# Filler matmuls on the tensor engine during the routing phase between the last attention tile and the first expert

A Trainium2 kernel in raw Bass, reviewed for correctness before it was run.

## The reference

~~~python
import math
import jax, jax.numpy as jnp
from jax import lax
import numpy as np
D_MODEL = 1024
BATCH = 1
SEQ = 512
DEPTH = 1
GRID_W = 64
HEAD_DIM = 64
ATTN_WIDTH = D_MODEL // 2
N_ATTN_HEADS = ATTN_WIDTH // HEAD_DIM
N_KV_HEADS = N_ATTN_HEADS // 4
KV_WIDTH = N_KV_HEADS * HEAD_DIM
SSM_WIDTH = D_MODEL // 2
SSM_HEAD_DIM = 64
SSM_HEADS = SSM_WIDTH // SSM_HEAD_DIM
SSM_GROUPS = 2
SSM_STATE = 128
SSM_CHUNK = 128
CONV_K = 5
XBC_WIDTH = SSM_WIDTH + 2 * SSM_GROUPS * SSM_STATE
D_MIX = ATTN_WIDTH + SSM_WIDTH
IN_SPLITS = (ATTN_WIDTH,
             ATTN_WIDTH + KV_WIDTH,
             ATTN_WIDTH + 2 * KV_WIDTH,
             ATTN_WIDTH + 2 * KV_WIDTH + SSM_WIDTH,
             ATTN_WIDTH + 2 * KV_WIDTH + SSM_WIDTH + XBC_WIDTH)
IN_WIDTH = IN_SPLITS[-1] + 2 * SSM_HEADS
Q_BLOCK = 128
ROPE_THETA = 10000.0
ROPE_AXIS_DIM = HEAD_DIM // 2
N_EXPERTS = 32
TOP_K = 4
D_EXPERT = D_MODEL
SWIGLU_LIMIT = 7.0
SWIGLU_ALPHA = 1.702
MOE_BLOCK = 128
EPS = 1e-6
kernel_name = "hymba_ssd_axial_gqa_moe_encoder"
def rms_norm(x, gain):
    xf = x.astype(jnp.float32)
    y = xf * lax.rsqrt(jnp.mean(xf * xf, axis=-1, keepdims=True) + EPS)
    return (y * gain.astype(jnp.float32)).astype(x.dtype)
def axial_rope_tables(seq_len):
    rows = seq_len // GRID_W
    row = jnp.repeat(jnp.arange(rows, dtype=jnp.float32), GRID_W)
    col = jnp.tile(jnp.arange(GRID_W, dtype=jnp.float32), rows)
    inv_freq = ROPE_THETA ** (-jnp.arange(0, ROPE_AXIS_DIM, 2, dtype=jnp.float32) / ROPE_AXIS_DIM)
    ang_r = row[:, None] * inv_freq
    ang_c = col[:, None] * inv_freq
    return jnp.cos(ang_r), jnp.sin(ang_r), jnp.cos(ang_c), jnp.sin(ang_c)
def rope_1d(x, cos, sin):
    x1, x2 = jnp.split(x, 2, axis=-1)
    c = cos[:, None, :].astype(x.dtype)
    s = sin[:, None, :].astype(x.dtype)
    return jnp.concatenate([x1 * c - x2 * s, x2 * c + x1 * s], axis=-1)
def axial_rope(x, tables):
    cr, sr, cc, sc = tables
    return jnp.concatenate([rope_1d(x[..., :ROPE_AXIS_DIM], cr, sr),
                            rope_1d(x[..., ROPE_AXIS_DIM:], cc, sc)], axis=-1)
def block_attention(q, k, v):
    b, l, h, d = q.shape
    g = h // N_KV_HEADS
    nb = l // Q_BLOCK
    scale = 1.0 / math.sqrt(d)
    qb = q.reshape(b, nb, Q_BLOCK, N_KV_HEADS, g, d).transpose(1, 0, 2, 3, 4, 5)
    def one_block(qi):
        s = jnp.einsum('bqkgd,bskd->bkgqs', qi, k).astype(jnp.float32) * scale
        p = jax.nn.softmax(s, axis=-1).astype(v.dtype)
        return jnp.einsum('bkgqs,bskd->bqkgd', p, v)
    o = lax.map(one_block, qb)
    return o.transpose(1, 0, 2, 3, 4, 5).reshape(b, l, h * d)
def ssd_chunked(x, dt, a, bm, cm):
    b, l, h, p = x.shape
    n = bm.shape[-1]
    c = l // SSM_CHUNK
    x = x.reshape(b, c, SSM_CHUNK, h, p)
    dt = dt.reshape(b, c, SSM_CHUNK, h)
    bm = bm.reshape(b, c, SSM_CHUNK, h, n)
    cm = cm.reshape(b, c, SSM_CHUNK, h, n)
    a_cum = jnp.cumsum(jnp.moveaxis(dt * a, 2, -1), axis=-1)
    xdt = x * dt[..., None]
    seg = a_cum[..., :, None] - a_cum[..., None, :]
    tri = jnp.tril(jnp.ones((SSM_CHUNK, SSM_CHUNK), dtype=bool))
    decay = jnp.exp(jnp.where(tri, seg, -jnp.inf))
    cb = jnp.einsum('bcqhn,bcshn->bchqs', cm, bm)
    y_diag = jnp.einsum('bchqs,bcshp->bcqhp', cb * decay, xdt)
    decay_to_end = jnp.exp(a_cum[..., -1:] - a_cum)
    states = jnp.einsum('bcshn,bchs,bcshp->bchpn', bm, decay_to_end, xdt)
    chunk_decay = jnp.exp(a_cum[..., -1])
    def step(carry, inp):
        st, dec = inp
        return carry * dec[..., None, None] + st, carry
    init = jnp.zeros((b, h, p, n), jnp.float32)
    _, prev = lax.scan(step, init, (jnp.moveaxis(states, 1, 0), jnp.moveaxis(chunk_decay, 1, 0)))
    prev = jnp.moveaxis(prev, 0, 1)
    y_off = jnp.einsum('bcqhn,bchpn,bchq->bcqhp', cm, prev, jnp.exp(a_cum))
    return (y_diag + y_off).reshape(b, l, h, p)
def ssm_branch(z, xbc, dt_raw, conv_w, conv_b, dt_bias, a_log, d_skip, norm_gain):
    b, l, _ = xbc.shape
    f32 = jnp.float32
    xbc = lax.conv_general_dilated(xbc, conv_w[:, None, :].astype(xbc.dtype), window_strides=(1,),
                                   padding=[(CONV_K // 2, CONV_K // 2)],
                                   dimension_numbers=('NWC', 'WIO', 'NWC'),
                                   feature_group_count=XBC_WIDTH) + conv_b
    xbc = jax.nn.silu(xbc)
    xs, bm, cm = jnp.split(xbc, [SSM_WIDTH, SSM_WIDTH + SSM_GROUPS * SSM_STATE], axis=-1)
    rep = SSM_HEADS // SSM_GROUPS
    xs = xs.reshape(b, l, SSM_HEADS, SSM_HEAD_DIM).astype(f32)
    bm = jnp.repeat(bm.reshape(b, l, SSM_GROUPS, SSM_STATE).astype(f32), rep, axis=2)
    cm = jnp.repeat(cm.reshape(b, l, SSM_GROUPS, SSM_STATE).astype(f32), rep, axis=2)
    dt = jax.nn.softplus(dt_raw.astype(f32).reshape(b, l, 2, SSM_HEADS) + dt_bias.astype(f32))
    a = -jnp.exp(a_log.astype(f32))
    y_fwd = ssd_chunked(xs, dt[:, :, 0], a[0], bm, cm)
    flip = lambda t: jnp.flip(t, axis=1)
    y_bwd = flip(ssd_chunked(flip(xs), flip(dt[:, :, 1]), a[1], flip(bm), flip(cm)))
    y = y_fwd + y_bwd + xs * d_skip.astype(f32)[:, None]
    y = y.reshape(b, l, SSM_WIDTH) * jax.nn.silu(z.astype(f32))
    y = rms_norm(y.reshape(b, l, SSM_GROUPS, SSM_WIDTH // SSM_GROUPS),
                 norm_gain.reshape(SSM_GROUPS, SSM_WIDTH // SSM_GROUPS))
    return y.reshape(b, l, SSM_WIDTH).astype(z.dtype)
def moe_ffn(h, w_router, b_router, w_gate, b_gate, w_up, b_up, w_down, b_down):
    b, l, d = h.shape
    t = h.reshape(-1, d)
    n_tok = t.shape[0]
    logits = (t @ w_router + b_router).astype(jnp.float32)
    top_val, top_idx = lax.top_k(logits, TOP_K)
    top_w = jax.nn.softmax(top_val, axis=-1)
    n_assign = n_tok * TOP_K
    flat_e = top_idx.reshape(-1)
    flat_tok = jnp.repeat(jnp.arange(n_tok, dtype=jnp.int32), TOP_K)
    flat_w = top_w.reshape(-1)
    counts = jnp.bincount(flat_e, length=N_EXPERTS)
    padded = (counts + MOE_BLOCK - 1) // MOE_BLOCK * MOE_BLOCK
    pad_end = jnp.cumsum(padded)
    pad_start = pad_end - padded
    start = jnp.cumsum(counts) - counts
    order = jnp.argsort(flat_e)
    sorted_e = flat_e[order]
    dest = pad_start[sorted_e] + jnp.arange(n_assign) - start[sorted_e]
    n_rows = n_assign + N_EXPERTS * MOE_BLOCK
    row_tok = jnp.zeros((n_rows,), jnp.int32).at[dest].set(flat_tok[order])
    row_w = jnp.zeros((n_rows,), jnp.float32).at[dest].set(flat_w[order])
    n_blocks = n_rows // MOE_BLOCK
    block_e = jnp.minimum(jnp.searchsorted(pad_end, jnp.arange(n_blocks) * MOE_BLOCK, side='right'),
                          N_EXPERTS - 1)
    xs = t[row_tok].reshape(n_blocks, MOE_BLOCK, d)
    def expert_block(args):
        xb, e = args
        g = xb @ w_gate[e] + b_gate[e]
        u = xb @ w_up[e] + b_up[e]
        g = jnp.minimum(g, SWIGLU_LIMIT)
        u = jnp.clip(u, -SWIGLU_LIMIT, SWIGLU_LIMIT)
        act = g * jax.nn.sigmoid(SWIGLU_ALPHA * g) * (u + 1.0)
        return act @ w_down[e] + b_down[e]
    ys = lax.map(expert_block, (xs, block_e)).reshape(n_rows, d)
    out = jnp.zeros_like(t).at[row_tok].add(ys * row_w[:, None].astype(t.dtype))
    return out.reshape(b, l, d)
def setup_inputs(seed: int = 0) -> dict:
    key = jax.random.key(seed)
    ks = jax.random.split(key, 24)
    f32 = jnp.float32
    nrm = lambda k, shape, s: jax.random.normal(k, shape, f32) * s
    gain = lambda k, shape: 1.0 + 0.02 * jax.random.normal(k, shape, f32)
    dt0 = jnp.exp(jax.random.uniform(ks[7], (DEPTH, 2, SSM_HEADS), f32) * (math.log(0.1) - math.log(0.001)) + math.log(0.001))
    return {
        "x": nrm(ks[0], (BATCH, SEQ, D_MODEL), 1.0),
        "norm_mix": gain(ks[1], (DEPTH, D_MODEL)),
        "w_in": nrm(ks[2], (DEPTH, D_MODEL, IN_WIDTH), D_MODEL ** -0.5),
        "q_norm": gain(ks[3], (DEPTH, HEAD_DIM)),
        "k_norm": gain(ks[4], (DEPTH, HEAD_DIM)),
        "conv_w": nrm(ks[5], (DEPTH, CONV_K, XBC_WIDTH), CONV_K ** -0.5),
        "conv_b": nrm(ks[6], (DEPTH, XBC_WIDTH), 0.02),
        "dt_bias": dt0 + jnp.log(-jnp.expm1(-dt0)),
        "a_log": jnp.log(jax.random.uniform(ks[8], (DEPTH, 2, SSM_HEADS), f32, 1.0, 16.0)),
        "d_skip": gain(ks[9], (DEPTH, SSM_HEADS)),
        "ssm_norm": gain(ks[10], (DEPTH, SSM_WIDTH)),
        "attn_norm": gain(ks[11], (DEPTH, ATTN_WIDTH)),
        "w_out": nrm(ks[12], (DEPTH, D_MIX, D_MODEL), D_MIX ** -0.5),
        "norm_ffn": gain(ks[13], (DEPTH, D_MODEL)),
        "w_router": nrm(ks[14], (DEPTH, D_MODEL, N_EXPERTS), D_MODEL ** -0.5),
        "b_router": nrm(ks[15], (DEPTH, N_EXPERTS), 0.01),
        "w_gate": nrm(ks[16], (DEPTH, N_EXPERTS, D_MODEL, D_EXPERT), D_MODEL ** -0.5),
        "b_gate": nrm(ks[17], (DEPTH, N_EXPERTS, D_EXPERT), 0.01),
        "w_up": nrm(ks[18], (DEPTH, N_EXPERTS, D_MODEL, D_EXPERT), D_MODEL ** -0.5),
        "b_up": nrm(ks[19], (DEPTH, N_EXPERTS, D_EXPERT), 0.01),
        "w_down": nrm(ks[20], (DEPTH, N_EXPERTS, D_EXPERT, D_MODEL), D_EXPERT ** -0.5),
        "b_down": nrm(ks[21], (DEPTH, N_EXPERTS, D_MODEL), 0.01),
    }
def reference(x, norm_mix, w_in, q_norm, k_norm, conv_w, conv_b, dt_bias, a_log, d_skip,
              ssm_norm, attn_norm, w_out, norm_ffn, w_router, b_router, w_gate, b_gate,
              w_up, b_up, w_down, b_down):
    b, l, _ = x.shape
    rope = axial_rope_tables(l)
    for i in range(DEPTH):
        hn = rms_norm(x, norm_mix[i])
        proj = hn @ w_in[i]
        q, k, v, z, xbc, dt_raw = jnp.split(proj, IN_SPLITS, axis=-1)
        q = axial_rope(rms_norm(q.reshape(b, l, N_ATTN_HEADS, HEAD_DIM), q_norm[i]), rope)
        k = axial_rope(rms_norm(k.reshape(b, l, N_KV_HEADS, HEAD_DIM), k_norm[i]), rope)
        v = v.reshape(b, l, N_KV_HEADS, HEAD_DIM)
        attn = rms_norm(block_attention(q, k, v), attn_norm[i])
        ssm = ssm_branch(z, xbc, dt_raw, conv_w[i], conv_b[i], dt_bias[i], a_log[i],
                         d_skip[i], ssm_norm[i])
        x = x + jnp.concatenate([attn, ssm], axis=-1) @ w_out[i]
        x = x + moe_ffn(rms_norm(x, norm_ffn[i]), w_router[i], b_router[i], w_gate[i], b_gate[i],
                        w_up[i], b_up[i], w_down[i], b_down[i])
    return x
_drawn_inputs = setup_inputs
def setup_inputs(seed=0):
    import zlib
    import numpy as np
    out = dict(_drawn_inputs(seed))
    spreads = {}
    factors = {'d_skip': 13.317, 'b_router': 2.782, 'b_gate': 8.0, 'b_up': 24.381, 'b_down': 8.0}
    for name, (base, spread) in spreads.items():
        noise = np.random.default_rng([zlib.crc32(name.encode()), seed]).standard_normal(out[name].shape)
        drawn = base * np.exp(spread * noise) if base else spread * noise
        out[name] = __import__('jax').numpy.asarray(drawn.astype(out[name].dtype))
    for name, factor in factors.items():
        out[name] = (out[name] * factor).astype(out[name].dtype)
    return out
~~~

## The kernel before

This version passed the check below.

Parts that the change does not touch are left out, as marked.

~~~python
import concourse.bass as bass
from concourse import mybir
from collections import namedtuple
from contextlib import ExitStack
import numpy as np
F32 = mybir.dt.float32
F32R = mybir.dt.float32r
I32 = mybir.dt.int32
U32 = mybir.dt.uint32
ALU = mybir.AluOpType
ACT = mybir.ActivationFunctionType
AX = mybir.AxisListType
P = 128
SEQ, DM = 512, 1024
NT = SEQ // P
KT = DM // P
HD = 64
NH, NKV = 8, 2
SH, SG, SN = 8, 2, 128
HPG = SH // SG
AW = NH * HD
KVW = NKV * HD
SW = SH * HD
GW = SW // SG
XBC = SW + 2 * SG * SN
CONV = 5
# ... lines 27 to 29 left out
INW = DT0 + 2 * SH
CT = XBC // P
NE, TOPK = 32, 4
DE = DM
EPS = 1e-6
LIMIT, ALPHA = 7.0, 1.702
GRID_W = 64
IW = 52
KP = 2
PIECES = KT // KP
NRING = 17
SLOT = 4096
NQ = 4
QW = DM // NQ
TOK = 32
PAIR, HW = 2 * TOK, 2 * QW
MAX_GROUPS = 4
MAX_OVER = NE + SEQ * TOPK // P
GROUP = 16
FAR = 8192.0
RANK_GROUPS = [3, 3] + [5] * 2 + [4] * 3 + [3] * 7 + [2] * 15 + [1] * 3
FIXED = 2
PACE = 2.65
# ... lines 53 to 61 left out
RANK_AT = positions()
GROUPS_AT = [RANK_GROUPS[r] for r in RANK_AT]
# ... lines 64 to 72 left out
VISITS, AT = visits()
NV = len(VISITS)
OVER_TABLE = ("o", None, 0)
# ... lines 76 to 108 left out
TURNING = turning_uses()
UNITS = product_units()
STREAM = weight_stream()
SETS = 3
RING_AT = (0, 1, 12, 13, 16, 4, 5, 6, 2, 7, 8, 14, 15, 10, 11, 3, 9)
OVER_USES = [("d", 0), ("r", 0), ("x", 0), ("x", 1), ("a", 0), ("a", 1)]
C_LE, C_GE, C_GT, C_LT, C_ID, C_ONE, C_SLOT = (n * P for n in range(7))
C_REP = 7 * P
C_R64 = C_REP + P
C_RSP = C_R64 + P
C_GM = C_RSP + P
C_EPS = C_GM + 2 + MAX_GROUPS
C_ROW = C_EPS + 1
C_Q4 = C_ROW + 1
C_QB = C_Q4 + 1
C_H2 = C_QB + 1
C_HB = C_H2 + 1
C_RK = C_HB + 1
C_CAP = C_RK + 1
C_KCOL = C_CAP + 1
C_IOTA = C_KCOL + 1
C_FAR = C_IOTA + NE
C_TOK = C_FAR + MAX_GROUPS
C_FOLD = C_TOK + NT
C_COS = C_FOLD + 2 * SH
C_SIN = C_COS + NT * HD
C_END = C_SIN + NT * HD
BLOCK_AT = (0, 2, 1, 3)
NCOL = 8 + 8 + CONV * CT + 4 + 4 + 8
PAR = NCOL + 2 * SH + 2 * SH + SH + NE + 2 * HD
# ... lines 139 to 226 left out
CHANNELS = (6, 7, 4, 5, 0, 1, 2, 3)
NPAIR = NT * NH // 2
PT, PV = 2, 3
YO, TS, OS = 2, 6, 8
RS, OP, TH, LG = 5, 8, 9, 10
STEPS = LG + 4 * (NT - 1) + 2
# ... lines 233 to 235 left out
def hybrid_layer(nc, d, out, hn):
    ctx = ExitStack()
    with ctx:
        def sem(name):
            return ctx.enter_context(nc.semaphore(name))
        big = ctx.enter_context(nc.sbuf_tensor("ring", [P, 8 * SLOT], F32))
        ring, rows = big[:, 0:6 * SLOT], big[:, 6 * SLOT:8 * SLOT]
        REST = 20440
        rest = ctx.enter_context(nc.sbuf_tensor("rest", [P, REST], F32))
# ... lines 245 to 249 left out
        def cut(ap, *sizes):
            names = "abcd"[:len(sizes)]
            return ap.rearrange(f"p ({' '.join(names)}) -> p {' '.join(names)}", **dict(zip(names, sizes)))
        const = take(C_END)
        c_le, c_ge, c_gt, c_lt, ident, ones, slot_rank = (const[:, n * P:(n + 1) * P] for n in range(7))
        cos_t = cut(const[:, C_COS:C_SIN], NT, HD)
        sin_t = cut(const[:, C_SIN:C_END], NT, HD)
        eps_c, row_c, tok_c = const[:, C_EPS:C_EPS + 1], const[:, C_ROW:C_ROW + 1], const[:, C_TOK:C_FOLD]
        one_c = ones[:, 0:1]
        fold_c = const[:, C_FOLD:C_COS]
        rep_c, rep64_c, repsp_c = (const[:, n:n + P] for n in (C_REP, C_R64, C_RSP))
        gm_c = const[:, C_GM:C_EPS]
        iota, far_c = const[:, C_IOTA:C_IOTA + NE], const[:, C_FAR:C_TOK]
        q4_c, qb_c, rk_c, cap_c, kcol_c = (const[:, n:n + 1] for n in (C_Q4, C_QB, C_RK, C_CAP, C_KCOL))
        h2_c, hb_c = const[:, C_H2:C_H2 + 1], const[:, C_HB:C_HB + 1]
        gains = take((NH + NKV) * HD)
        kT_w = take(NKV * SEQ)
# ... lines 267 to 302 left out
        QKW = (NH + NKV) * HD
# ... lines 304 to 342 left out
        bias_x, hT_x = xpad_w[:, 0:3 * QW], xpad_w[:, 3 * QW:4 * QW]
        onehot = const[:, 0:NT * P]
        slots = [big[:, n * KP * DE:(n + 1) * KP * DE] for n in range(16)] + [xs_w]
        pieces = [cut(slots[n], KP, DE) for n in RING_AT]
# ... lines 347 to 370 left out
        pair = [ctx.enter_context(nc.psum_tensor(f"pair{n}", [P, 1024], F32)) for n in range(4)]
        bank = [pair[n // 2][:, n % 2 * 512:n % 2 * 512 + 512] for n in range(8)]
        RINGB = 7
        order = units()
# ... lines 375 to 378 left out
        def wait_full(eng, u):
            turn, b = where[u]
            eng.wait_ge(psum_full[b], turn + 1)
            return bank[b]
        def freed(ins, u):
            ins.then_inc(psum_free[where[u][1]], 1)
# ... lines 385 to 404 left out
        s_nb = sem("row_max")
        s_of, s_ofree = sem("attn_full"), sem("attn_taken")
        s_ys, s_yn = sem("ssd_rows"), sem("ssd_rstd")
        s_an, s_sq = sem("attn_rstd"), sem("attn_squares")
# ... lines 409 to 444 left out
        WEIGHTS = ("w_gate", "w_up", "w_down")
        def piece_source(m, e, r):
            return d[WEIGHTS[m]][0, e].rearrange("(r p k) n -> r p k n", p=P, k=KP)[r]
        BIASES = ("b_gate", "b_up", "b_down")
# ... lines 449 to 491 left out
        def turn_bank(b):
            return bank[7 - b]
        def wait_turned(eng, use):
            turn, b = use
# ... lines 496 to 539 left out
        def overflow(eng, body):
            count = over_count(eng)
            with eng.Fori(0, MAX_OVER // GROUP) as group:
                with eng.If(group * GROUP < count):
                    with eng.Fori(0, GROUP) as n:
                        q = group * GROUP + n
                        with eng.If(q < count):
                            body(q)
        block = ctx.enter_context(nc.Block(no_gpsimd_drain=True))
        @block.sync
        def _(sp):
# ... lines 551 to 557 left out
            for k in range(KT):
                sp.dma_start(hTm[:, k, :], xT_d[k]).then_inc(s_xT[k], 16)
                sp.dma_start(w_in[:, k, XBC0:INW], w_in_d[:, k, XBC0:INW]).then_inc(s_wx[k], 16)
            sp.dma_start(const, d["const"]).then_inc(s_const, 16)
            for t in range(NT):
                sp.dma_start(xsb[:, t, :], x_d[t]).then_inc(s_x[t], 16)
# ... lines 564 to 737 left out
        def _(act):
# ... lines 739 to 746 left out
            LN_AND_EXP = "natural_log_exp_and_others"
# ... lines 748 to 836 left out
            for s in range(STEPS):
# ... lines 838 to 853 left out
                if (i := turn_at(s, RS, 4)) is not None:
                    if i:
                        act.wait_ge(s_ofree, i)
                    copy_out(f"rs{i}", rsT)
                if (i := turn_at(s, RS + 2, 4)) is not None:
                    act.wait_ge(s_ofree, i + 1)
                    nc.scalar.activation(sqT, mixaT[i % 2].rearrange("p a b -> p (a b)"), ACT.Square).then_inc(s_sq, 1)
                if (i := turn_at(s, YO + 2, 3)) is not None:
# ... lines 862 to 945 left out
        def _(dve):
# ... lines 947 to 1137 left out
            for s in range(STEPS):
                if (i := turn_at(s, RS + 2, 4)) is not None:
                    wait_taken(dve, f"rs{i}")
                    dve.wait_ge(s_of, 4 * i + 4)
                    if i >= 2:
                        wait_full(dve, f"op{i - 2}b")
                    tt(mixaT[i % 2], cut(bank[7][:, :], NH // 2, P), cut(rsT, NH // 2, P)).then_inc(s_ofree, 1)
                if (i := turn_at(s, TS, 3)) is not None:
                    dve.wait_ge(s_yn, i + 1)
# ... lines 1147 to 1156 left out
                if (t := turn_at(s, OP + 1, 4)) is not None:
# ... lines 1158 to 1164 left out
                    dve.wait_ge(s_an, t + 1)
                    add_rows("op", t, True)
                if s < NPAIR:
                    if s >= 2:
# ... lines 1169 to 1339 left out
            for m in range(1, NT):
                link(v.scalar_tensor_tensor(out=nch, in0=over_e, scalar=float(m * P), in1=nch, op0=ALU.is_gt, op1=ALU.add))
            link(v.tensor_tensor_scan(out=cume, data0=ones[:, 0:NE], data1=nch, initial=0.0, op0=ALU.mult, op1=ALU.add))
            v.tensor_copy(over_n.bitcast(I32), cume[:, NE - 1:NE])
            link(tt(cums, cume, nch, ALU.subtract))
# ... lines 1345 to 1393 left out
            LINKS = 2
# ... lines 1395 to 1419 left out
        def _(pe):
            T = nc.tensor
            def begin(u):
                turn, b = where[u]
                if turn:
                    pe.wait_ge(psum_free[b], turn)
                return bank[b]
            def end(ins, u):
                ins.then_inc(psum_full[where[u][1]], 1)
# ... lines 1429 to 1438 left out
            for k in range(KT):
                if k == KT - 1:
                    pe.wait_ge(s_rd, NT)
                    ps = begin("rb")
                    end(T.matmul(ps[:, :], ones, rdiag.rearrange("p a b -> p (a b)"), start=True, stop=True), "rb")
                pe.wait_ge(s_xg, k + 1)
                pe.wait_ge(s_wx[k], 16)
# ... lines 1446 to 1455 left out
            for n, ch in enumerate(CHANNELS[4:]):
# ... lines 1457 to 1460 left out
                if n == 0:
                    wait_taken(pe, "dt")
                    ps = begin("dtr")
                    for t in range(NT):
                        last = T.matmul(ps[:, t * 16:(t + 1) * 16], dtT[:, t * P:(t + 1) * P], fold_c,
                                        start=True, stop=True)
                    end(last, "dtr")
            def project(u, t, a, b, src=None, w=None):
# ... lines 1469 to 1479 left out
            def decays(c):
# ... lines 1481 to 1483 left out
                for g in range(SG):
                    last = T.matmul(ps[:, g * P:(g + 1) * P], xc[:, 4 + g, c * P:(c + 1) * P],
                                    xc[:, 6 + g, c * P:(c + 1) * P], start=True, stop=True)
                end(last, f"cb{c}")
                for di, beyond in (("f", c_gt), ("b", c_lt)):
                    for g in range(SG):
                        u, k = f"sg{c}{di}{g}", k_seg[0]
                        pe.wait_ge(s_sm, k + 1)
                        ps = begin(u)
                        end(T.matmul(ps[:, :], beyond, sm[k % 2].rearrange("p a b -> p (a b)"), start=True, stop=True), u)
                        k_seg[0] += 1
            pe.wait_ge(s_win[1], 16)
# ... lines 1496 to 1501 left out
            for n, (m, r) in enumerate(((c_le, f), (c_ge, b), (c_gt, f), (c_lt, b))):
                T.matmul(ps[:, :, n * 8:n * 8 + 8], m, r, start=True, stop=True)
            end(T.matmul(ps[:, :, 32:48], ones, da, start=True, stop=True), "cs")
            heads(0)
            pe.wait_ge(s_xc, CT)
# ... lines 1507 to 1522 left out
            for c in range(NT):
# ... lines 1524 to 1526 left out
                pe.wait_ge(s_g, 4 * c + 4)
                ps = begin(f"yd{c}")
                xdtf, xdtb, xwf, xwb = xd[c % 2]
                for h in range(SH):
                    g, hh = divmod(h, HPG)
                    o = slice(h * HD, (h + 1) * HD)
                    T.matmul(ps[:, o], gdec[c % 2][g][:, hh, :], xdtf[:, o], start=True, stop=False)
                    last = T.matmul(ps[:, o], gdec[c % 2][2 + g][:, hh, :], xdtb[:, o], start=False, stop=True)
                end(last, f"yd{c}")
                for name, w, has in (("sf", xwf, c < NT - 1), ("sb", xwb, c > 0)):
                    if has:
                        ps = begin(f"{name}{c}")
                        for g in range(SG):
                            last = T.matmul(ps[:, g * GW:(g + 1) * GW], brows[:, c, g * SN:(g + 1) * SN],
                                            w[:, g * GW:(g + 1) * GW], start=True, stop=True)
                        end(last, f"{name}{c}")
            def attend(p):
                i, j = divmod(p, 4)
                if i and j == 0:
                    pe.wait_ge(s_ofree, i)
                for h in range(2):
                    wait_taken(pe, f"p{p}{'ab'[h]}")
                kv = 2 * j // (NH // NKV)
                for kt in range(NT):
                    for h in range(2):
                        last = T.matmul(bank[7][h * HD:(h + 1) * HD, j * P:(j + 1) * P], vs[:, kt, kv * HD:(kv + 1) * HD],
                                        probsT[p % 2 * 2 + h][:, kt, :], start=(kt == 0), stop=(kt == NT - 1))
                last.then_inc(s_of, 1)
            def out_half(u, src, w, h, between=None):
                ps = begin(u)
                for k in range(KT // 2):
                    if between and k in between:
                        between[k]()
                    last = T.matmul(ps[:, :], src[:, k, :], w[:, k, h * 512:h * 512 + 512],
                                    start=(k == 0), stop=(k == KT // 2 - 1))
                end(last, u)
            def attn_squares(t):
                pe.wait_ge(s_sqs, t + 1)
                ps = bank[where[f"an{t}"][1]]
                end(T.matmul(ps[:, 0:1], sqT[:, 0:P], one_c, start=True, stop=True), f"an{t}")
            def before_last_tile():
                pe.wait_ge(s_cnt, NT - 1)
                ps = begin("cue")
                for t in range(NT - 1):
                    for k in range(t + 1):
                        last = T.matmul(ps[:, t * NE:(t + 1) * NE], ones if k < t else c_lt, msk[:, k, :],
                                        start=(k == 0), stop=(k == t))
                end(last, "cue")
            for t in range(NT):
                wait_taken(pe, f"tk{t}")
            for s in range(STEPS):
                if s < NPAIR:
                    i, j = divmod(s, 4)
                    pss = [begin(f"s{s}{h}") for h in "ab"]
                    for h in range(2):
                        r = slice(h * HD, (h + 1) * HD)
                        end(T.matmul(pss[h][:, :], qT[r, j, i * P:(i + 1) * P], kT[r, 2 * j // (NH // NKV), :],
                                     start=True, stop=True), f"s{s}{'ab'[h]}")
                if 0 <= s - PT < NPAIR:
                    n = s - PT
                    for h in range(2):
                        wait_taken(pe, f"s{n}{'ab'[h]}")
                        transposes(f"p{n}{'ab'[h]}", [probs[n % 2 * 2 + h][:, k * P:(k + 1) * P] for k in range(NT)])
                if (i := turn_at(s, RS, 4)) is not None:
                    pe.wait_ge(s_rs, i + 1)
                    transposes(f"rs{i}", [rsq[:, n * P:(n + 1) * P] for n in range(NH // 2)])
                if 0 <= s - PV < NPAIR:
                    attend(s - PV)
                if (i := turn_at(s, TS, 3)) is not None:
                    pe.wait_ge(s_mixs, i + 1)
                    transposes(f"ts{i}", [mixs[i % 2][:, n * P:(n + 1) * P] for n in range(4)])
                if (c := turn_at(s, YO, 3)) is not None:
                    pe.wait_ge(s_prev, 1)
                    for name, prev, has in (("yf", prevf, c > 0), ("yb", prevb, c < NT - 1)):
                        if has:
                            ps = begin(f"{name}{c}")
                            for g in range(SG):
                                last = T.matmul(ps[:, g * GW:(g + 1) * GW], xc[:, 6 + g, c * P:(c + 1) * P],
                                                prev[c][:, g * GW:(g + 1) * GW], start=True, stop=True)
                            end(last, f"{name}{c}")
                if (t := turn_at(s, OS, 3)) is not None:
                    wait_taken(pe, f"ts{t}")
                    pe.wait_ge(s_wos, 16)
                    for h in range(2):
                        out_half(f"os{t}{'ab'[h]}", mixsT[t % 2], w_out_s, h)
                if (t := turn_at(s, OP, 4)) is not None:
                    pe.wait_ge(s_ofree, t + 1)
                    pe.wait_ge(s_wog, KT // 2)
                    begin(f"an{t}")
                    out_half(f"op{t}a", mixaT[t % 2], w_out_a, 0, {3: lambda: attn_squares(t)})
                    if t == NT - 1:
                        before_last_tile()
                    out_half(f"op{t}b", mixaT[t % 2], w_out_a, 1)
                if (t := turn_at(s, TH, 4)) is not None:
                    for h in range(2):
                        wait_taken(pe, f"op{t}{'ab'[h]}")
                        transposes(f"th{t}{'ab'[h]}", [x1[:, t, n * P:(n + 1) * P] for n in range(4 * h, 4 * h + 4)])
                if (t := turn_at(s, LG, 4)) is not None:
                    wait_taken(pe, f"th{t}a")
                    pe.wait_ge(s_wrg, 1)
                    ps = begin(f"lg{t}")
                    for k in range(KT):
                        if k == KT // 2:
                            wait_taken(pe, f"th{t}b")
                        last = T.matmul(ps[:, 0:NE], hrT[:, k, :], wr[:, k, :], start=(k == 0), stop=(k == KT - 1))
                    end(last, f"lg{t}")
            def turning(use):
                turn, b = use
                at_least(pe, s_tfree[b], turn)
                return turn_bank(b)
            def turned(ins, use):
                ins.then_inc(s_tfull[use[1]], 1)
            def dispatch(vi):
                pe.wait_ge(s_oh, vi.n + 1)
                use = vi.turns["d", 0]
                ps = turning(use)
                c = spread(vi)
                buf = cut((onehot_x if vi.off else onehot)[:, 0:NT * c], NT, c)
                for t in range(NT):
                    last = T.matmul(ps[0:c, 0:2], buf[:, t, :], pay[vi.b][:, t, :], start=(t == 0), stop=(t == NT - 1))
                turned(last, use)
            def replicate(vi):
                wait_turn_taken(pe, vi.turns["d", 0])
                use = vi.turns["r", 0]
                ps = turning(use)
                c = spread(vi)
                p, n = pairs(vi), pairs(vi) + singles(vi)
                for a, b, copies in ((0, p, repsp_c if vi.G == 2 else rep64_c), (p, n, rep_c)):
                    if a < b:
                        last = T.matmul(ps[:, 2 * a:2 * b], copies[0:c, :],
                                        dmask[vi.b][0:c, a:b, :].rearrange("p a b -> p (a b)"), start=True, stop=True)
                turned(last, use)
            def kp_rows(ap, blocks):
                return ap.rearrange("p (r i k) -> p r i k", r=blocks, k=KP)
            def turn_rows(vi):
                pe.wait_ge(s_gath[vi.b], 16 * (vi.gathers + 1))
                c = turned_width(vi)
                for h in range(2):
                    use = vi.turns["x", h]
                    ps = turning(use)
                    for k in range(4):
                        r, kk = divmod(4 * h + k, KP)
                        last = T.transpose(ps[:, k * c:(k + 1) * c], kp_rows(hrow[vi.b][0:c, :], PIECES)[:, r, :, kk],
                                           ident[0:c, 0:c])
                    turned(last, use)
            def turn_act(vi):
                pe.wait_ge(s_act_, vi.n + 1)
                for h in range(last_part(vi) + 1):
                    use = vi.turns["a", h]
                    ps = turning(use)
                    rows = kp_rows(ub_b[vi.b][:, 0:vi.G * QW], vi.G)
                    for n in range(min(2, vi.G - 2 * h) * KP):
                        g, kk = divmod(n, KP)
                        last = T.transpose(ps[:, n * P:(n + 1) * P], rows[:, 2 * h + g, :, kk], ident)
                    turned(last, use)
            def product(vi, m, piece, first, last_visit, hooks=None):
                turn, n = vi.units[m]
                at_least(pe, s_ufree[n], turn)
                ps = pair[n]
                c = vi.G * TOK
                if m < 2:
                    for h in range(2):
                        wait_turn_taken(pe, vi.turns["x", h])
                    xT = cut(turned_rows(vi)[:, 0:KT * c], KT, c)
                else:
                    for h in range(last_part(vi) + 1):
                        wait_turn_taken(pe, vi.turns["a", h])
                    aT = [cut(aT_b[vi.b][:, col:col + w], 4, 2, PAIR) if w == HW else
                          cut(aT_b[vi.b][:, col:col + w], 2, NQ, TOK) for _, col, w in part_columns(vi)]
                for r in range(PIECES):
                    pturn, slot = piece(m, r)
                    if first:
                        pe.wait_ge(s_raw[slot], 16 * (pturn + 1))
                    for kk in range(KP):
                        k = r * KP + kk
                        if hooks and k in hooks:
                            hooks[k]()
                        for n_, col, w in part_columns(vi):
                            t0, tn = col * TOK // QW, w * TOK // QW
                            if m < 2:
                                x = xT[:, k, t0:t0 + tn]
                            else:
                                x = aT[n_][:, r % 2 * KP + kk, r // 2, :] if w == HW else aT[n_][:, kk, r, :]
                            for q in range(DM // w):
                                last = T.matmul(ps[q * tn:(q + 1) * tn, col:col + w], x,
                                                pieces[slot][:, kk, q * w:(q + 1) * w],
                                                start=(k == 0 and col % 512 == 0), stop=(k == KT - 1),
                                                skip_group_check=True)
                    if last_visit and r < PIECES - 1:
                        last.then_inc(s_used[slot], 1)
                last.then_inc(s_ufull[n], 1)
                return slot
            def stage(j, m, hooks=None):
                last_slot = None
                for n, vi in enumerate(visit_at[j]):
                    product(vi, m, lambda m, r: at_piece[m, j, r], n == 0, n == len(visit_at[j]) - 1,
                            hooks if n == 0 else None)
            def each(fn, vs_):
                for vi in vs_:
                    fn(vi)
            ps = begin("cum")
            for t in range(NT - 1):
                T.matmul(ps[:, 0:NE], ones, msk[:, t, :], start=(t == 0), stop=False)
            pe.wait_ge(s_cnt, NT)
            end(T.matmul(ps[:, 0:NE], c_lt, msk[:, NT - 1, :], start=False, stop=True), "cum")
            pe.wait_ge(s_ofree, NT)
            (v0,), (v1,) = visit_at[0], visit_at[1]
            dispatch(v0)
            ps = begin("cnt")
            for t in range(NT):
                last = T.matmul(ps[:, 0:NE], ones, msk[:, t, :], start=(t == 0), stop=(t == NT - 1))
            end(last, "cnt")
            ps = begin("cnc")
            for t in range(NT):
                last = T.matmul(ps[0:NE, 0:1], msk[:, t, :], one_c, start=(t == 0), stop=(t == NT - 1))
            end(last, "cnc")
            pe.wait_ge(s_key, 1)
            ps = begin("rnk")
            end(T.matmul(ps[:, 0:NE], ones[0:NE, :], less[0:NE, :], start=True, stop=True), "rnk")
            pe.wait_ge(s_prm, 1)
            ps = begin("prm")
            T.matmul(ps[:, 0:NE], ones[0:NE, :], prow[0:NE, :], start=True, stop=True)
            end(T.matmul(ps[:, NE:2 * NE], ones[0:NE, :], capped[0:NE, :], start=True, stop=True), "prm")
            for b in range(RINGB):
                turns = sum(1 for _, bb in where.values() if bb == b)
                pe.wait_ge(psum_free[b], turns)
            turn_rows(v0)
            def over_table():
                pe.wait_ge(s_ovf, 1)
                use = at_turn[OVER_TABLE]
                ps = turning(use)
                turned(T.matmul(ps[:, 0:2 * IW], ones, rhs2.rearrange("p a b -> p (a b)"), start=True, stop=True), use)
            for j in range(NE + 1):
                if j < NE:
                    during_gate, during_up = {}, {}
                    if j:
                        during_gate[1] = lambda: each(turn_act, visit_at[j - 1])
                    else:
                        during_gate[1] = lambda: replicate(v0)
                        during_gate[2] = lambda: dispatch(v1)
                        during_gate[3] = lambda: replicate(v1)
                        during_up[1] = over_table
                    if j + 2 < NE:
                        during_gate[5] = lambda: each(dispatch, visit_at[j + 2])
                        during_up[6] = lambda: each(replicate, visit_at[j + 2])
                    if j + 1 < NE:
                        during_up[3] = lambda: each(turn_rows, visit_at[j + 1])
                    stage(j, 0, during_gate)
                    stage(j, 1, during_up)
                else:
                    each(turn_act, visit_at[j - 1])
                if j:
                    stage(j - 1, 2)
            pe.wait_ge(s_over, 1)
            def over_steps(q):
                vi = over_visit(q)
                dispatch(vi)
                replicate(vi)
                turn_rows(vi)
                for m in range(3):
                    if m == 2:
                        turn_act(vi)
                    product(vi, m, lambda m, r: over_piece(q, m * PIECES + r), True, True)
            overflow(pe, over_steps)
INPUTS = ["x", "w_in", "w_out", "norm_ffn", "w_router", "w_gate", "b_gate", "w_up", "b_up", "w_down", "b_down"]
def kernel(**inputs):
    import concourse.bacc as bacc
    from concourse.bass_utils import run_bass_kernel_spmd
    nc = bacc.Bacc("TRN2", target_bir_lowering=False, num_devices=1)
    arrays, d = {}, {}
    for name in INPUTS:
        arrays[f"in_{name}"] = np.ascontiguousarray(inputs[name])
    arrays["in_xT"] = np.ascontiguousarray(inputs["x"][0].T)
    arrays["in_par"] = parameters(inputs)
    arrays["in_const"] = constants()
    for name, a in arrays.items():
        d[name[3:]] = nc.dram_tensor(name, a.shape, mybir.dt.from_np(a.dtype), kind="ExternalInput").ap()
    out = nc.dram_tensor("out", (1, SEQ, DM), F32, kind="ExternalOutput").ap()
    hn = nc.dram_tensor("normed_rows", (SEQ, DM), F32, kind="Internal").ap()
    hybrid_layer(nc, d, out, hn)
    r = run_bass_kernel_spmd(nc, [arrays], core_ids=[0])
    return r.results[0]["out"]
~~~

## The change

Between the last router tile and the first expert's products, the tensor engine mostly waits for small vector steps, so its clock gate may fall back to half rate just before the long weight stream. The change adds `keep_clock(n)`, which issues n matmuls of 384 columns with no consumer at the points where that engine would otherwise idle. They multiply constants already in SBUF and write columns 128 to 511 of bank 7, which attention has finished with and whose first columns alone serve the small dispatch result. The wait on `s_ofree` moves up so that the bank is free before the first filler.

~~~diff
--- before.py
+++ after.py
@@ -1723,14 +1723,19 @@
                             hooks if n == 0 else None)
             def each(fn, vs_):
                 for vi in vs_:
                     fn(vi)
+            def keep_clock(n):
+                for _ in range(n):
+                    T.matmul(bank[7][:, P:512], ones, const[:, 0:512 - P], start=True, stop=True)
             ps = begin("cum")
             for t in range(NT - 1):
                 T.matmul(ps[:, 0:NE], ones, msk[:, t, :], start=(t == 0), stop=False)
+            pe.wait_ge(s_ofree, NT)
+            keep_clock(3)
             pe.wait_ge(s_cnt, NT)
             end(T.matmul(ps[:, 0:NE], c_lt, msk[:, NT - 1, :], start=False, stop=True), "cum")
-            pe.wait_ge(s_ofree, NT)
+            keep_clock(2)
             (v0,), (v1,) = visit_at[0], visit_at[1]
             dispatch(v0)
             ps = begin("cnt")
             for t in range(NT):
@@ -1739,15 +1744,18 @@
             ps = begin("cnc")
             for t in range(NT):
                 last = T.matmul(ps[0:NE, 0:1], msk[:, t, :], one_c, start=(t == 0), stop=(t == NT - 1))
             end(last, "cnc")
+            keep_clock(1)
             pe.wait_ge(s_key, 1)
             ps = begin("rnk")
             end(T.matmul(ps[:, 0:NE], ones[0:NE, :], less[0:NE, :], start=True, stop=True), "rnk")
+            keep_clock(2)
             pe.wait_ge(s_prm, 1)
             ps = begin("prm")
             T.matmul(ps[:, 0:NE], ones[0:NE, :], prow[0:NE, :], start=True, stop=True)
             end(T.matmul(ps[:, NE:2 * NE], ones[0:NE, :], capped[0:NE, :], start=True, stop=True), "prm")
+            keep_clock(7)
             for b in range(RINGB):
                 turns = sum(1 for _, bb in where.values() if bb == b)
                 pe.wait_ge(psum_free[b], turns)
             turn_rows(v0)
~~~

## The check

The check is the build for the chip, then a run in the instruction-level simulator with its race detector on. The run must end, and the outputs must be finite and agree with the reference within bounds. The ways it can end:

A. it passes
B. a data race: two accesses to the same memory (SBUF, PSUM or DRAM) that nothing orders, a PSUM bank conflict among them
C. a semaphore race: a wait that different increments can meet, or an increment or clear that is not ordered with a wait and can change what the wait sees
D. deadlock or hang: instructions wait on each other for ever, whether the build finds the cycle, the simulator stops, or the run times out
E. NaN or inf turns up in an output or on the way
F. wrong values: finite, but they differ from the reference by more than the check allows
G. a read of memory that was never written or still holds another tile's data, or an access out of bounds
H. the build refuses the kernel: no space, an operand or instruction that the hardware rules do not allow, or a check of the builder such as low-precision accumulation
I. the chip stops the program with an error

## The review, before the run

**SBUF operand of the fillers (least trust).** `keep_clock` streams `const[:, 0:512 - P]`, columns 0 to 383, which hold `c_le`, `c_ge` and `c_gt`. The same bytes are given away earlier: `onehot = const[:, 0:NT * P]`, columns 0 to 511. `dispatch(v0)` reads `onehot[:, 0:NT * c]` unless `vi.off` is set. Stage 0 has one visit, so `v0` should have offset 0. With 3 groups of 32, c would be 96, and the table would cover columns 0 to 383 exactly.

Ordering, step by step:
- The last increment the tensor engine gives before `keep_clock(2)` is the `end(..., "cum")`.
- The one-hot table depends on the running counts, so its writer for the last tile can start once `cum` is full.
- `keep_clock(2)` comes after that increment, waits for nothing and signals nothing.
- `dispatch(v0)` then waits `pe.wait_ge(s_oh, vi.n + 1)`. The writer of that table cannot have waited for the two fillers, because no semaphore tells it about them.

So the filler's read of columns 0 to 383 and the one-hot write have no order. Before the change, the last reader of a constant in columns 0 to 511 was `c_lt` in `cum`, whose completion released the writer.

The seven fillers after `prm` repeat the fault. Once `dispatch(v0)` has signalled `turned` and `prm` is full, the table may be rewritten for `v1`. `keep_clock(7)` still reads it, and does not release the writer.

**Bank 7.** `turn_bank(b)` is `bank[7 - b]`. The old `s_ofree` wait directly before `dispatch(v0)` shows that this dispatch lands in bank 7. It writes `ps[0:c, 0:2]` and then signals `turned`, so another engine reads those two columns. `keep_clock(1)` follows `cnt` and `cnc` with no wait on `s_tfree` and writes columns 128 to 511 of the same bank. Separate columns do not help. The Trainium skill's PSUM page says accesses by different engines collide per bank and 32-partition quadrant, disjoint columns included. That is a second unordered pair. `turn_rows` is safe by its own wait in `turning`; the fillers skip that protocol.

**Checked and found safe.**
- `keep_clock(3)` against attention: `s_ofree >= NT` covers the last read of bank 7 by the `mixaT` multiply, and `attend` writes from the same engine.
- The moved wait: the four `s_ofree` increments come from the step loop and do not depend on `cum`, so no cycle arises.
- The open `cum` group: its bank is one of 0 to 6, so a filler's `start=True` in bank 7 leaves its written-bits alone.
- The dispatch accumulation: its four matmuls run without a filler between them. A later `start=True` clears bits, not the data in columns 0 and 1.
- Shapes: 128 by 128 stationary, 384 moving columns, and 384 fp32 outputs inside one bank. All operands are fp32.
- `ones` starts at column 640, outside the alias.
- Values: no one reads columns 128 to 511 before `turn_rows` writes its own. One-hot numbers in place of the triangles do no numerical harm.
- Semaphore counts: the fillers increment nothing, so no wait value shifts.

The results would probably be correct in any one timing. What fails is the ordering, which the race detector examines. The one escape is a detector that needs real overlap in time together with favourable timing, and seven fillers after `prm` make that less likely.

A 6%, B 88%, C 1%, D 1%, E 1%, F 1%, G 1%, H 1%, I 0%.

Forecast: B

## The result

The version failed with a data race.

~~~text
RaceCondition: Single-core race (core 0)
WRITE(rest) without proper synchronization with prior op READ(rest) which is PE instruction #805, but this WRITE is only synchronized with PE instructions through #803.
Prior Instruction I-8043 :  PE Matmult out=[dt.float32@pair3_set+640:[[1024, 128], [1, 384]]] in=[dt.float32@rest_set:[[20440, 128], [1, 384]], dt.float32@rest_set+640:[[20440, 128], [1, 128]]] start_tensor_calc=True stop_tensor_calc=True tile_size=(128, 128) tile_position=(0, 0) 
Current Instruction I-4105 : DVE TensorScalarPtr wait:S[payload_ready]>=1 out=[dt.float32@rest_set+288:[[20440, 128], [1, 96]]] in=[dt.float32@rest_set+768:[[20440, 128], [1, 96]], 1, dt.float32@rest_set+10423:[[20440, 128], [1, 1]]] op0=AluOpType.add reverse0=False op1=AluOpType.is_equal reverse1=False apply_transpose=False is_tensor_scalar_addr=False is_scalar_tensor_tensor=False is_tensor_tensor_scan=False negate_second_output=False 
~~~

## The repair

A later version passed the same check. Against the failing version:

~~~diff
--- before.py
+++ after.py
@@ -1718,52 +1718,52 @@
                 return slot
             def stage(j, m, hooks=None):
                 last_slot = None
                 for n, vi in enumerate(visit_at[j]):
                     product(vi, m, lambda m, r: at_piece[m, j, r], n == 0, n == len(visit_at[j]) - 1,
                             hooks if n == 0 else None)
             def each(fn, vs_):
                 for vi in vs_:
                     fn(vi)
-            def keep_clock(n):
+            def keep_clock(ps, n):
                 for _ in range(n):
-                    T.matmul(bank[7][:, P:512], ones, const[:, 0:512 - P], start=True, stop=True)
+                    T.matmul(ps[:, P:512], ones, const[:, C_ID:C_ID + 3 * P], start=True, stop=True)
             ps = begin("cum")
             for t in range(NT - 1):
                 T.matmul(ps[:, 0:NE], ones, msk[:, t, :], start=(t == 0), stop=False)
             pe.wait_ge(s_ofree, NT)
-            keep_clock(3)
+            keep_clock(bank[7], 3)
             pe.wait_ge(s_cnt, NT)
             end(T.matmul(ps[:, 0:NE], c_lt, msk[:, NT - 1, :], start=False, stop=True), "cum")
-            keep_clock(2)
+            keep_clock(bank[7], 2)
             (v0,), (v1,) = visit_at[0], visit_at[1]
             dispatch(v0)
             ps = begin("cnt")
             for t in range(NT):
                 last = T.matmul(ps[:, 0:NE], ones, msk[:, t, :], start=(t == 0), stop=(t == NT - 1))
             end(last, "cnt")
             ps = begin("cnc")
             for t in range(NT):
                 last = T.matmul(ps[0:NE, 0:1], msk[:, t, :], one_c, start=(t == 0), stop=(t == NT - 1))
             end(last, "cnc")
-            keep_clock(1)
+            ps = begin("rnk")
+            keep_clock(ps, 1)
             pe.wait_ge(s_key, 1)
-            ps = begin("rnk")
             end(T.matmul(ps[:, 0:NE], ones[0:NE, :], less[0:NE, :], start=True, stop=True), "rnk")
-            keep_clock(2)
+            ps = begin("prm")
+            keep_clock(ps, 2)
             pe.wait_ge(s_prm, 1)
-            ps = begin("prm")
             T.matmul(ps[:, 0:NE], ones[0:NE, :], prow[0:NE, :], start=True, stop=True)
             end(T.matmul(ps[:, NE:2 * NE], ones[0:NE, :], capped[0:NE, :], start=True, stop=True), "prm")
-            keep_clock(7)
             for b in range(RINGB):
                 turns = sum(1 for _, bb in where.values() if bb == b)
                 pe.wait_ge(psum_free[b], turns)
+            keep_clock(turn_bank(v0.turns["x", 0][1]), 6)
             turn_rows(v0)
             def over_table():
                 pe.wait_ge(s_ovf, 1)
                 use = at_turn[OVER_TABLE]
                 ps = turning(use)
                 turned(T.matmul(ps[:, 0:2 * IW], ones, rhs2.rearrange("p a b -> p (a b)"), start=True, stop=True), use)
             for j in range(NE + 1):
                 if j < NE:
                     during_gate, during_up = {}, {}
~~~

## Which parts matter

Each of these was run through the same check:

- the repair without its part at lines 1761 to 1761 (from `turn_rows(v0)`) of the failing version: passed the check

## Why

**The fault.** `keep_clock` streams `const[:, 0:512 - P]`, which is columns 0 to 383, and another line gives those bytes to the routing tables: `onehot = const[:, 0:NT * P]`. The fillers also carry no semaphore increment, so no other engine can learn that they have finished reading before TensorE's next increment.

**The message, decoded.**
- The reader's moving operand is `rest` at offset 0, 384 wide, and its stationary operand is `rest` at offset 640, which is `ones`. Its output `pair3+640` is bank 7, column 128. That is a `keep_clock` matmul.
- The writer is a VectorE `is_equal` on 96 columns. It reads `rest+768`, which is `slot_rank` (6 × 128), and writes `rest+288`.
- `dispatch` cuts the table into NT blocks of c columns. With c = 96, 288 = 3 × 96, so the write is the t = 3 block, columns 288 to 383. It lies inside the filler's 0 to 383.

**The order of events.** The writer is ordered with TensorE only through #803, and the filler is #805. `keep_clock(2)` directly follows `end(..., "cum")`, so with `cum`'s last matmul as #803 the two fillers are #804 and #805.

The fillers of `keep_clock(3)` do not fit. At least `cum`'s three earlier matmuls separate them from the last increment before them. The second filler after `rnk` and the second after `prm` have the same distance of two. However, v0's table must be written before `dispatch(v0)`, which comes earlier, and that write already races with the pair after `cum`.

`cum` full releases the last tile's one-hot on VectorE. TensorE goes on to two fillers that read the same columns. Its next increment is `dispatch(v0)`'s `turned`, which itself waits on `s_oh` for that table. So no semaphore can order the write after the two reads. Before the change, the instruction on that increment was also the last one before `dispatch(v0)` to read a constant in the shared columns, namely `c_lt`.

**The repair.** The operand becomes `const[:, C_ID:C_ID + 3 * P]`, columns 512 to 895: `ident`, `ones` and `slot_rank`. None lies under `onehot`, and the racing VectorE instruction only reads `slot_rank`. This cures the race, because reads no longer meet writes.

The other lines move fillers out of bank 7 once `dispatch(v0)` has used it. One filler goes into the `rnk` bank and two into the `prm` bank. Each comes after its `begin` and before its `end`, so the unit's increment covers it. This addresses a different risk: writing bank 7 while the dispatch result is being read. No run isolates those lines, so the evidence does not show whether the detector would have objected there next.

The seven fillers after `prm` are dropped and six are added before `turn_rows(v0)`. The repair without those six passed, so they are filler work only and no part of the cure.

The smallest repair for the reported message is the operand line alone (not run). It might leave the bank 7 pair.

**Not settled.** The loop that writes the table is left out, so the evidence does not show why t = 3 is named and not an earlier block. It also does not show whether later tables would have raced with the later fillers.

## On a chip

The reported pair should do no harm to values: whatever the filler reads goes to columns 128 to 511 of bank 7, no line shown uses what the fillers leave there, and the VectorE write lands either way. This rests on the code. The fillers written to bank 7 after `dispatch(v0)` could be worse if its result is still being read, since the Trainium skill's PSUM page says a TensorE write and another engine's read on the same bank and quadrant at the same time raise an error and mostly corrupt the read; no run shows that this happened.

## The review in hindsight

The review was right in letter and in place. The deciding step was to set the streamed columns against the alias `onehot = const[:, 0:NT * P]` and then look for a semaphore that could tell the writer the fillers were done: "`keep_clock(2)` comes after that increment, waits for nothing and signals nothing." It derived c = 96 and the range 0 to 383 before the message showed them.

One sentence does not fit the rest: "The results would probably be correct in any one timing." The review had just named an unordered TensorE write to bank 7 beside a read of columns 0 and 1. By the page it cites, a collision there can return wrong data on a chip. The sentence is supported for the SBUF pair, not for such a collision.

The bank 7 pair and the later fillers' races with later tables remain unconfirmed. The run stopped at the first message, and no run isolates the repair's bank moves.

## What to carry to other kernels

An instruction whose result nobody uses still reads its operands and occupies its bank. Before adding filler work, check whether any operand's bytes are also given to another name, and choose operands that are never overwritten.
An instruction placed after an engine's last increment is invisible to the other engines until the next one. Ask which increment releases the next writer of each operand and the next user of the output bank, and check that the filler comes before that increment or stays off that memory.
